# A change to a kernel

A Trainium2 kernel in Tile. Each change is traced through the code before it is run; then its result is given, and at the end why.

## The reference

~~~python
import jax, jax.numpy as jnp
from jax import lax
import numpy as np
D_MODEL = 1024
BATCH = 1
SEQ = 512
DEPTH = 1
D_CONV = D_MODEL // 2
CONV_W = 3
D_RWKV = D_MODEL // 2
HEAD_SIZE = 64
N_HEADS = D_RWKV // HEAD_SIZE
DECAY_LORA = 64
ICLR_LORA = 64
GATE_LORA = 128
GN_EPS = 64e-5
D_FF = 2816
RMS_EPS = 1e-6
COLS_A = 3 * D_CONV
COLS_B = 3 * D_RWKV + DECAY_LORA + ICLR_LORA + GATE_LORA
COLS_G = 2 * D_MODEL
COLS_IN = COLS_A + COLS_B + COLS_G
SPLIT_B = [D_RWKV, 2 * D_RWKV, 3 * D_RWKV, 3 * D_RWKV + DECAY_LORA, 3 * D_RWKV + DECAY_LORA + ICLR_LORA]
kernel_name = "hybrid_shortconv_rwkv7_macaron"
def rms_norm(x, g):
    xf = x.astype(jnp.float32)
    y = xf * lax.rsqrt(jnp.mean(xf * xf, axis=-1, keepdims=True) + RMS_EPS)
    return (y * g.astype(jnp.float32)).astype(x.dtype)
def swiglu(x, w_gate, w_up, w_down):
    return (jax.nn.silu(x @ w_gate) * (x @ w_up)) @ w_down
def token_shift(p):
    return jnp.pad(p, ((0, 0), (1, 0), (0, 0)))[:, :-1]
def causal_dwconv(u, w):
    return lax.conv_general_dilated(
        u, w[:, None, :].astype(u.dtype), window_strides=(1,),
        padding=[(CONV_W - 1, 0)], dimension_numbers=("NWC", "WIO", "NWC"),
        feature_group_count=u.shape[-1])
def wkv7_scan(r, w, k, v, a, b):
    bsz, _, h, n = r.shape
    def step(S, inp):
        r_t, w_t, k_t, v_t, a_t, b_t = inp
        sa = jnp.einsum("bhvk,bhk->bhv", S, a_t)
        S = S * w_t[:, :, None, :] + sa[..., None] * b_t[:, :, None, :] + v_t[..., None] * k_t[:, :, None, :]
        y = jnp.einsum("bhvk,bhk->bhv", S, r_t)
        return S, y
    xs = tuple(jnp.moveaxis(t, 1, 0) for t in (r, w, k, v, a, b))
    S0 = jnp.zeros((bsz, h, n, n), jnp.float32)
    _, ys = lax.scan(step, S0, xs)
    return jnp.moveaxis(ys, 0, 1)
def setup_inputs(seed: int = 0) -> dict:
    key = jax.random.key(seed)
    ks = iter(jax.random.split(key, 40))
    f32 = jnp.float32
    def nrm(shape, scale):
        return jax.random.normal(next(ks), shape, f32) * scale
    def gain(shape):
        return 1.0 + 0.01 * jax.random.normal(next(ks), shape, f32)
    L = DEPTH
    return {
        "x": jax.random.normal(next(ks), (BATCH, SEQ, D_MODEL), f32),
        "ffn1_norm": gain((L, D_MODEL)),
        "ffn1_w_gate": nrm((L, D_MODEL, D_FF), D_MODEL ** -0.5),
        "ffn1_w_up": nrm((L, D_MODEL, D_FF), D_MODEL ** -0.5),
        "ffn1_w_down": nrm((L, D_FF, D_MODEL), D_FF ** -0.5),
        "mix_norm": gain((L, D_MODEL)),
        "w_in": nrm((L, D_MODEL, COLS_IN), D_MODEL ** -0.5),
        "conv_w": nrm((L, CONV_W, D_CONV), CONV_W ** -0.5),
        "w_out_a": nrm((L, D_CONV, D_MODEL), D_CONV ** -0.5),
        "mu_b": jax.random.uniform(next(ks), (L, COLS_B), f32),
        "w0": nrm((L, D_RWKV), 0.5) - 0.5,
        "w_decay_up": nrm((L, DECAY_LORA, D_RWKV), 0.5 * DECAY_LORA ** -0.5),
        "a0": nrm((L, D_RWKV), 0.1),
        "w_iclr_up": nrm((L, ICLR_LORA, D_RWKV), ICLR_LORA ** -0.5),
        "w_gate_up": nrm((L, GATE_LORA, D_RWKV), GATE_LORA ** -0.5),
        "k_k": 0.85 + nrm((L, D_RWKV), 0.05),
        "k_a": 1.0 + nrm((L, D_RWKV), 0.05),
        "r_k": nrm((L, N_HEADS, HEAD_SIZE), 0.1),
        "ln_x_w": gain((L, D_RWKV)),
        "ln_x_b": nrm((L, D_RWKV), 0.01),
        "w_out_b": nrm((L, D_RWKV, D_MODEL), D_RWKV ** -0.5),
        "w_o": nrm((L, D_MODEL, D_MODEL), D_MODEL ** -0.5),
        "ffn2_norm": gain((L, D_MODEL)),
        "ffn2_w_gate": nrm((L, D_MODEL, D_FF), D_MODEL ** -0.5),
        "ffn2_w_up": nrm((L, D_MODEL, D_FF), D_MODEL ** -0.5),
        "ffn2_w_down": nrm((L, D_FF, D_MODEL), D_FF ** -0.5),
        "final_norm": gain((D_MODEL,)),
    }
def token_mixer(h, w_in, conv_w, w_out_a, mu_b, w0, w_decay_up, a0, w_iclr_up,
                w_gate_up, k_k, k_a, r_k, ln_x_w, ln_x_b, w_out_b, w_o):
    bsz, t, _ = h.shape
    f32 = jnp.float32
    p = h @ w_in
    pa, pb, pg = jnp.split(p, [COLS_A, COLS_A + COLS_B], axis=-1)
    b_gate, c_gate, u = jnp.split(pa, 3, axis=-1)
    y_a = (b_gate * causal_dwconv(c_gate * u, conv_w)) @ w_out_a
    pb = pb + (token_shift(pb) - pb) * mu_b
    r, k, v, xw, xa, xg = jnp.split(pb, SPLIT_B, axis=-1)
    w_log = -jax.nn.softplus(-(w0 + jnp.tanh(xw) @ w_decay_up)) - 0.5
    decay = jnp.exp(-jnp.exp(w_log.astype(f32)))
    iclr = jax.nn.sigmoid(a0 + xa @ w_iclr_up)
    g = jax.nn.sigmoid(xg) @ w_gate_up
    def heads(z):
        return z.astype(f32).reshape(bsz, t, N_HEADS, HEAD_SIZE)
    kk = heads(k * k_k)
    kk = kk / jnp.maximum(jnp.sqrt(jnp.sum(kk * kk, axis=-1, keepdims=True)), 1e-12)
    k = k * (1.0 + (iclr - 1.0) * k_a)
    rh, kh, vh, ah = heads(r), heads(k), heads(v), heads(iclr)
    y = wkv7_scan(rh, heads(decay), kh, vh, -kk, kk * ah)
    mu = jnp.mean(y, axis=-1, keepdims=True)
    var = jnp.mean(jnp.square(y - mu), axis=-1, keepdims=True)
    y = (y - mu) * lax.rsqrt(var + GN_EPS)
    y = (y * ln_x_w.astype(f32).reshape(N_HEADS, HEAD_SIZE)
         + ln_x_b.astype(f32).reshape(N_HEADS, HEAD_SIZE))
    y = y + jnp.sum(rh * kh * r_k.astype(f32), axis=-1, keepdims=True) * vh
    y = y.reshape(bsz, t, D_RWKV).astype(h.dtype)
    y_b = (y * g) @ w_out_b
    g_a, g_b = jnp.split(pg, 2, axis=-1)
    merged = jax.nn.sigmoid(g_a) * y_a + jax.nn.sigmoid(g_b) * y_b
    return merged @ w_o
def reference(x, ffn1_norm, ffn1_w_gate, ffn1_w_up, ffn1_w_down, mix_norm, w_in,
              conv_w, w_out_a, mu_b, w0, w_decay_up, a0, w_iclr_up, w_gate_up,
              k_k, k_a, r_k, ln_x_w, ln_x_b, w_out_b, w_o, ffn2_norm,
              ffn2_w_gate, ffn2_w_up, ffn2_w_down, final_norm):
    for l in range(DEPTH):
        x = x + 0.5 * swiglu(rms_norm(x, ffn1_norm[l]), ffn1_w_gate[l], ffn1_w_up[l], ffn1_w_down[l])
        x = x + token_mixer(rms_norm(x, mix_norm[l]), w_in[l], conv_w[l], w_out_a[l], mu_b[l],
                            w0[l], w_decay_up[l], a0[l], w_iclr_up[l], w_gate_up[l],
                            k_k[l], k_a[l], r_k[l], ln_x_w[l], ln_x_b[l], w_out_b[l], w_o[l])
        x = x + 0.5 * swiglu(rms_norm(x, ffn2_norm[l]), ffn2_w_gate[l], ffn2_w_up[l], ffn2_w_down[l])
    return rms_norm(x, final_norm)
_first_inputs = setup_inputs
def setup_inputs(seed=0):
    import zlib
    import numpy as np
    out = dict(_first_inputs(seed))
    spreads = {}
    factors = {'ffn1_norm': 8.0,
     'mix_norm': 5.644,
     'w_decay_up': 27.656,
     'a0': 5.055,
     'k_k': 64.0,
     'k_a': 3.816,
     'ln_x_w': 64.0,
     'ln_x_b': 64.0,
     'ffn2_norm': 64.0,
     'final_norm': 31.304,
     'w0': 8.0}
    for name, (base, spread) in spreads.items():
        noise = np.random.default_rng([zlib.crc32(name.encode()), seed]).standard_normal(out[name].shape)
        drawn = base * np.exp(spread * noise) if base else spread * noise
        out[name] = __import__('jax').numpy.asarray(drawn.astype(out[name].dtype))
    for name, factor in factors.items():
        out[name] = (out[name] * factor).astype(out[name].dtype)
    return out
_narrow_inputs = setup_inputs
def setup_inputs(seed=0):
    out = dict(_narrow_inputs(seed))
    wider = {'k_k': 12.0, 'ln_x_w': 12.0, 'ln_x_b': 12.0, 'ffn2_norm': 4.5, 'final_norm': 6.3}
    for name, times in wider.items():
        mean = out[name].mean()
        out[name] = (mean + times * (out[name] - mean)).astype(out[name].dtype)
    return out
_drawn_inputs = setup_inputs
def setup_inputs(seed=0):
    import zlib
    import numpy as np
    out = dict(_drawn_inputs(seed))
    spreads = {}
    factors = {}
    for name, (base, spread) in spreads.items():
        noise = np.random.default_rng([zlib.crc32(name.encode()), seed]).standard_normal(out[name].shape)
        drawn = base * np.exp(spread * noise) if base else spread * noise
        out[name] = __import__('jax').numpy.asarray(drawn.astype(out[name].dtype))
    for name, factor in factors.items():
        out[name] = (out[name] * factor).astype(out[name].dtype)
    return out
~~~

## The kernel

This version passes the check below. Parts that the changes do not touch are left out, as marked.

~~~python
import heapq
import re
from contextlib import ExitStack
import numpy as np
import concourse.bass as bass
import concourse.tile as tile
from concourse import mybir
from concourse._compat import with_exitstack
F32 = mybir.dt.float32
F32R = mybir.dt.float32r
AF = mybir.ActivationFunctionType
ALU = mybir.AluOpType
P = 128
S = 512
D = 1024
KT = D // P
DFF = 2816
FT = DFF // P
FJ = FT // 2
KH = KT // 2
HS = 64
NP = 4
NH = 8
NQ = S // P
CH = 64
NC = S // CH
# ... lines 27 to 33 stand in the diff
MIXER = steps("low", 1) + steps("key", 1) + steps("conv", 1) + steps("key", NP, 1) + steps("inv", 1) + steps("conv", NP, 1)
MIXER += steps("rec", NP) + steps("val", NP) + steps("lg", 1) + steps("pair", 2) + steps("ga", 2) + steps("pair", NP, 2)
MIXER += steps("ga", KT, 2) + steps("gb", KT)
UP = (0, 1, 5, 4, 6, 7, 3)
UP_ORDER = [(j, b) for j in range(EARLY) for b in UP[:2]] + [(j, b) for j in range(EARLY) for b in UP[2:]]
UP_ORDER += [(j, b) for j in range(EARLY, FJ) for b in UP]
DOWN_ORDER = (0, 2, 5, 4, 6, 3, 7)
VEC = {}
_o = 0
for _n, _c in (("ffn1_norm", 8), ("mu_b", 14), ("conv_w", 12), ("w0", 4), ("a0", 4),
               ("k_k", 4), ("k_a", 4), ("r_k", 4), ("ln_x_w", 4), ("ln_x_b", 4)):
    VEC[_n] = _o
    _o += _c
NVEC = _o
CST = {"ident": 0, "blk": 128, "strict": 256, "incl": 320, "scan": 384}
NCST = 384 + S
HC = NC // 2
class Part:
# ... lines 52 to 56 left out
    def keyed(self, key):
        return Part(self.tile, self.steps, self.arr, key)
    def keys(self):
        return self.key if isinstance(self.key, list) else [self.key]
    def meets(self, k):
        return k is None or self.key is None or k in self.keys()
    def bitcast(self, dt):
        return Part(self.tile, self.steps + (lambda ap: ap.bitcast(dt),), self.arr, self.key)
# ... lines 65 to 68 left out
    def rearrange(self, pat, **ax):
        left, right = [[g.strip("()").split() for g in re.findall(r"\([^)]*\)|\S+", side)] for side in pat.split("->")]
        dims = {}
        for g, n in zip(left, self.arr.shape):
            known = int(np.prod([ax.get(d, 1) for d in g]))
            for d in g:
                dims[d] = ax.get(d, n // known)
        flat = [d for g in left for d in g]
        a = self.arr.reshape([dims[d] for d in flat]).transpose([flat.index(d) for g in right for d in g])
        a = a.reshape([int(np.prod([dims[d] for d in g])) for g in right])
# ... lines 79 to 87 left out
class Slot:
    def __init__(self, pool, shape, dt, tag, name):
        self.pool, self.shape, self.dt, self.tag, self.name = pool, tuple(shape), dt, tag, name
        self.users, self.state, self.made, self.place, self.held = [], {}, None, None, {}
        self.psum, self.dram = tag == "ps", tag == "dram"
    def real(self):
        if self.made is None:
            self.made = self.pool.tile(list(self.shape), self.dt, tag=f"{self.tag}{self.place}" if self.place is not None else self.name, name=self.name)
        return self.made
TABLES = {AF.Silu: "silu", AF.Sigmoid: "sigmoid", AF.Tanh: "sigmoid", AF.Exp: "exp", AF.Sqrt: "sqrt"}
class Op:
    __slots__ = ("i", "ways", "deps", "outs", "left", "ready", "table", "end", "eng", "start", "port")
class Plan:
# ... lines 101 to 103 left out
    def spare(self, tag, ahead):
        return max([n for d, n in self.SPARE.get(tag, ()) if ahead > d], default=0)
# ... lines 106 to 115 left out
    def cost(eng, method, kw, out, parts):
        n = max([out.free] + [p.free for p in parts]) if eng != "PE" else out.free
# ... lines 118 to 126 left out
        if eng == "ACT":
            aps = sum(isinstance(kw.get(k), Part) for k in ("scale", "bias", "accum_out"))
            return (50 if parts and parts[0].tile.psum else 95) + n / 1.2 + 93 * aps
        if eng == "DVE":
            if method == "reciprocal":
                return 70 + 6.25 * n
            if method == "tensor_scalar" or (method == "tensor_copy" and not parts[0].tile.psum):
# ... lines 134 to 142 left out
    def add(self, ways, out, parts, extra=(), table=None):
        op = Op()
        op.port = sum(isinstance(p.tile, Slot) and not p.tile.psum and not p.tile.dram and p.free > 1 for p in parts)
        op.i, op.ways, op.table, op.outs = len(self.ops), ways, table, []
# ... lines 147 to 175 left out
    def order(self):
# ... lines 177 to 198 left out
        front, now, done = 0, 0.0, 0
# ... lines 200 to 316 left out
class Recorder:
# ... lines 318 to 320 left out
    def __getattr__(self, method):
        def record(*args, **kw):
# ... lines 323 to 326 left out
            out = kw.get("out", kw.get("ap"))
            extra = [kw["accum_out"]] if "accum_out" in kw else []
            parts = [v for k, v in kw.items() if isinstance(v, Part) and k not in ("out", "ap", "accum_out")]
            if method == "matmul" and not kw["start"]:
                parts.append(out)
            ways = {}
            for e in self.names:
                m = {"copy": "copy" if e == "ACT" else "tensor_copy"}.get(method, method)
# ... lines 335 to 344 left out
                some = out if isinstance(out, Part) else parts[0]
                ways[e] = (self.plan.cost(e, m, kw, some, parts), emit, size)
            if not isinstance(out, Part):
                hold = parts[0]
                return self.plan.add(ways, hold.keyed("dram"), parts, extra)
            return self.plan.add(ways, out, parts, extra, TABLES.get(kw.get("func")))
        return record
@with_exitstack
def layer_kernel(ctx: ExitStack, tc: tile.TileContext, xT, x, vecs, cst, gu1, dn1, win, wout, wo, gu2, dn2, lora, gateup, gmix, gff2, gfin, out):
    nc = tc.nc
    plan = Plan(tc, {"t2k": 61, "xh": 1, "xl": 1, "raw": 4, "whi": 4, "wlo": 4, "inv": 2, "ps": 8})
    V, A, G, T, Q = (Recorder(plan, e) for e in ("DVE", "ACT", "POOL", "PE", "SP"))
    VG = Recorder(plan, "DVE", "POOL")
# ... lines 358 to 360 left out
    wp = ctx.enter_context(tc.tile_pool(name="wp", bufs=1))
# ... lines 362 to 365 left out
    def t2k(name, shape=None, dt=F32):
        return Part(Slot(big, shape or [P, S], dt, "t2k", name))
    def wide(name):
        return Part(Slot(big, [P, S + 8], F32, "t2k", name))
    def psum(name="ps", shape=None):
        return Part(Slot(psp, shape or [P, S], F32, "ps", name))
# ... lines 372 to 380 left out
    one = fixed("one", [P, P])
# ... lines 382 to 385 left out
    scanm = cs[:, CST["scan"]:CST["scan"] + S]
    def mask4(which, rows):
        m = cs[rows, CST[which]:CST[which] + CH]
# ... lines 389 to 391 left out
    Q.dma_start(out=vec, in_=vecs)
    V.memset(eps_r, RMS_EPS)
    V.memset(eps_g, GN_EPS)
    V.tensor_scalar(out=omu, in0=vec[:, VEC["mu_b"]:VEC["mu_b"] + 14], scalar1=-1.0, scalar2=1.0, op0=ALU.mult, op1=ALU.add)
    G.memset(one, 1.0)
    warm = fixed("warm", [P, 1])
    A.activation(out=warm, in_=eps_r, func=AF.Identity)
    ps = psum("ps_warm")
    for _ in range(9):
        T.matmul(ps[:, 0:P], lhsT=one, rhs=one, start=True, stop=True)
    V.tensor_copy(out=ones_r, in_=one)
    V.tensor_scalar(out=oka, in0=vec[:, VEC["k_a"]:VEC["k_a"] + NP], scalar1=-1.0, scalar2=1.0, op0=ALU.mult, op1=ALU.add)
    stream = []
    def transfer(to, of, add):
        return lambda: G.dma_start(out=to, in_=of, max_dma_last_dim=8192, **({"accum_op": ALU.add} if add else {}))
    queue = []
    TURN = (0, 1, 2, 3, 4, 5, 9, 13)
    def staggered(groups):
        slots = [(8 * i + t, op) for i, g in enumerate(groups) for t, op in zip(TURN, g)]
        queue.extend(op for _, op in sorted(slots, key=lambda x: x[0]))
    def up_sums(name, w):
        got, groups = {}, []
        for j0 in range(0, FJ, 2):
            groups.append([])
            n = min(2, FJ - j0)
            f1, f2, f3, f4 = fs = [Part(Slot(dram, [n, P, D], F32, "dram", f"{name}{f}_{j0}")) for f in range(4)]
            for to, of, add in ((f1, 2, 0), (f3, 0, 0), (f2, 0, 0), (f4, 1, 0), (f1, 3, 1), (f3, 2, 1), (f2, f1, 1), (f4, f2, 1)):
                src = w[j0:j0 + n, of] if isinstance(of, int) else of
                groups[-1].append(transfer(to.rearrange("j p d -> p j d"), src.rearrange("j p d -> p j d"), add))
            for j in range(n):
                for f in range(4):
# ... lines 423 to 433 stand in the diff
                groups[-1].append(transfer(to, w[of, :, js] if isinstance(of, int) else of, add))
            for j in range(j0, j0 + n, 2):
                for f in range(4):
                    got[f, j] = fs[f][:, (j - j0) * S:min(j - j0 + 2, n) * S]
        staggered(groups)
        return got
# ... lines 440 to 451 stand in the diff
    def step_sums(n=1):
        for _ in range(n):
            nxt = next(summing, None)
            if nxt:
                at = len(plan.ops) - 1
                nxt().deps.add(at)
    for ft in range(FT):
        for gu in range(2):
            stream.append((gu1[ft, :, gu * D:(gu + 1) * D], D))
    down_stream(dn1, downs1)
    takes = {"low": lambda i: [24], "key": lambda i: [16 + i], "rec": lambda i: [12 + i], "val": lambda i: [20 + i], "lg": lambda i: [25],
             "conv": lambda i: [4 + i, 8 + i, i], "gb": lambda i: [34 + i]}
    for what, i in MIXER:
        if what == "ga":
            stream.append((win[26 + i], D))
            stream.append((wout[0, i // 2, :, (i % 2) * S:(i % 2 + 1) * S], S))
        else:
            for ct in takes.get(what, lambda i: [])(i):
# ... lines 470 to 477 stand in the diff
    pos = [0, 0]
    lo_eng = [V]
    def make(n, parts=1):
        new = []
        for src, w in stream[len(made):n]:
            raw = Part(Slot(wp, [P, D], F32, "raw", "raw"))
            hi = Part(Slot(wp, [P, D], F32R, "whi", "whi"))
            lo = Part(Slot(wp, [P, D], F32R, "wlo", "wlo"))
            new.append((src, w, raw, hi, lo))
            made.append((hi, lo))
        for i in range(parts):
            for src, w, raw, hi, lo in new:
                js = slice(i * w // parts, (i + 1) * w // parts)
                key = i if parts > 1 else None
                Q.dma_start(out=raw[:, js].keyed(key), in_=src[:, js])
                A.copy(out=hi[:, js].keyed(key), in_=raw[:, js].keyed(key))
                lo_eng[0].tensor_tensor(out=lo[:, js].keyed(key), in0=raw[:, js].keyed(key), in1=hi[:, js].keyed(key).bitcast(F32),
                                        op=ALU.subtract)
                yield
    def weights(ahead=2):
        i = pos[0]
        pos[0] += 1
        for _ in make(i + 1 + ahead):
            pass
        w = made[i]
        made[i] = None
        return w
    def mm3(ps, w, x, wsl, xsl, start, stop):
        whi, wlo = (t.keyed(wsl.start // (2 * P)) for t in w)
        xhi, xlo = x
        T.matmul(ps, lhsT=whi[:, wsl], rhs=xhi[:, xsl], start=start, stop=False)
        T.matmul(ps, lhsT=whi[:, wsl], rhs=xlo[:, xsl], start=False, stop=False)
        T.matmul(ps, lhsT=wlo[:, wsl], rhs=xhi[:, xsl], start=False, stop=stop)
    ALL = slice(0, S)
    def sl(i):
        return slice(i * P, (i + 1) * P)
    def operand():
        return Part(Slot(wp, [P, KT, S], F32R, "xh", "xh")), Part(Slot(wp, [P, KT, S], F32R, "xl", "xl"))
    def scaled(x_t, gcol, xg, kt):
        hi, lo = (t[:, kt].keyed(kt) for t in xg)
        A.activation(out=hi, in_=x_t, func=AF.Identity, scale=gcol)
        V.scalar_tensor_tensor(out=lo, in0=x_t, scalar=gcol, in1=hi.bitcast(F32), op0=ALU.mult, op1=ALU.subtract)
    def squares(x_t, acc, first):
        if first:
            A.activation(out=acc, in_=x_t, func=AF.Square)
        else:
            sq = t2k("sq")
            A.activation(out=sq, in_=x_t, func=AF.Square)
            G.tensor_tensor(out=acc, in0=acc, in1=sq, op=ALU.add)
    def split(t):
        hi = t2k("hi", dt=F32R)
        lo = t2k("lo", dt=F32R)
        AV.copy(out=hi, in_=t)
        VG.tensor_tensor(out=lo, in0=t, in1=hi.bitcast(F32), op=ALU.subtract)
        return hi, lo
    def total(mat, t):
        hi, lo = split(t)
        ps = psum("ps_sum")
        T.matmul(ps, lhsT=mat, rhs=hi, start=True, stop=False)
        T.matmul(ps, lhsT=mat, rhs=lo, start=False, stop=True)
        return ps
    def norm_rstd(acc):
        ps = total(ones_r, acc)
        rt = t2k("root")
        A.activation(out=rt, in_=ps, func=AF.Sqrt, scale=1.0 / D, bias=eps_r)
        rs = t2k("rstd")
        V.reciprocal(out=rs, in_=rt)
        return rs
    H = 2 * P
    def half_parts(t, half, eng):
        to = t2k("hp", [P, 2, 2 * P], F32R)
        src = t[:, half * H:half * H + H].keyed(half)
        A.copy(out=to[:, 0].keyed(0), in_=src)
        eng.tensor_tensor(out=to[:, 1].keyed(1), in0=src, in1=to[:, 0].keyed(0).bitcast(F32), op=ALU.subtract)
        return to[:, 0].keyed(0), to[:, 1].keyed(1)
    def gated(pair, rs):
        gg = t2k("gg")
        uu = t2k("uu")
        V.tensor_tensor(out=gg, in0=pair[0], in1=rs, op=ALU.mult)
        A.activation(out=gg, in_=gg, func=AF.Silu)
        V.tensor_tensor(out=uu, in0=pair[1], in1=rs, op=ALU.mult)
        V.tensor_tensor(out=gg, in0=gg, in1=uu, op=ALU.mult)
        return gg
    def ffn_up_raw(xg, xs, acc):
        hs, parts = [], []
        for ft in range(FT):
            pair = [psum("ps_gu") for _ in range(2)]
            ws = []
            for gu in range(2):
                ws.append(weights(2 if ft else 2 - gu))
                for kt in range(KT if ft else 0):
                    mm3(pair[gu], ws[gu], [t[:, kt].keyed(kt) for t in xg], sl(kt), ALL, kt == 0, kt == KT - 1)
            for kt in range(0 if ft else KT):
                for gu in range(2):
                    mm3(pair[gu], ws[gu], [t[:, kt].keyed(kt) for t in xg], sl(kt), ALL, kt == 0, kt == KT - 1)
            if ft == 0:
                for kt in range(KT):
                    squares(xs[kt], acc, kt == 0)
                rs = norm_rstd(acc)
            hs.append(gated(pair, rs))
            parts.append(half_parts(hs[-1], 0, G))
            if ft > 1:
                step_sums(2 if ft % 4 == 2 else 1)
        return list(zip(hs[::2], hs[1::2])), list(zip(parts[::2], parts[1::2]))
    SPLITS = 3
    split_left = [0]
    def channels(xg, ps, w):
        cols = [(0, NQ)]
        if split_left[0]:
            split_left[0] -= 1
            cols = [(0, 2), (2, NQ)]
        for a, b in cols:
            cs_ = slice(a * P, b * P)
            for kt in range(KT):
                x = [t[:, kt].keyed([(q, kt // 4) for q in range(a, b)]) for t in xg]
                mm3(ps[:, cs_], w, x, sl(kt), cs_, kt == 0, kt == KT - 1)
    def rstd_of(name, x3):
        ss = fixed(name, [P, 2])
        for hf in range(2):
            sq = t2k("sq")
            A.activation(out=sq, in_=x3[hf], func=AF.Square, accum_out=ss[:, hf:hf + 1].keyed(hf))
        V.tensor_tensor(out=ss[:, 0:1], in0=ss[:, 0:1], in1=ss[:, 1:2], op=ALU.add)
        A.activation(out=ss[:, 0:1], in_=ss[:, 0:1], func=AF.Sqrt, scale=1.0 / D, bias=eps_r)
        V.reciprocal(out=ss[:, 0:1], in_=ss[:, 0:1])
        return ss[:, 0:1]
    def renorm(name, q, x3, gain, xg, also=None):
        r_ = rstd_of(f"{name}{q}", x3)
        for hf in range(2):
            xn = t2k("xn")
            V.scalar_tensor_tensor(out=xn, in0=x3[hf], scalar=r_, in1=gain[hf], op0=ALU.mult, op1=ALU.mult)
            ps = psum("ps_xt").rearrange("p (k t) -> p k t", t=P)
            for j in range(4):
                T.transpose(out=ps[:, j], in_=xn[:, sl(j)], identity=ident)
            if also:
                also(q, hf, ps)
                if q >= 2 and hf == 0:
                    continue
# ... lines 615 to 641 stand in the diff
            t = t2k(name)
            Q.dma_start(out=t, in_=src[:, hf * S:(hf + 1) * S])
            out_.append(t)
        return out_
    def halve(t, form, q):
        for ks, hi, lo in form:
            hi, lo = (x[:, :, sl(q)].keyed((q, "t")) for x in (hi, lo))
            part = t.rearrange("p (k t) -> p k t", t=P)[:, ks]
            A.copy(out=hi, in_=part)
            V.tensor_tensor(out=lo, in0=part, in1=hi.bitcast(F32), op=ALU.subtract)
    def token_sums(xg):
        def tiles(i):
            whole = slice(0, KH)
            if i == 0:
                return [(whole, *(t[:, 0:KH, 2 * P:S] for t in xg))]
            if i == 1:
                return [(whole, *(Part(Slot(inv, [P, KH, 2 * P], F32R, "inv", f"tf{i}{part}")) for part in "hl"))]
            return [(slice(2 * k, 2 * k + 2), *(t2k(f"tf{i}{part}", [P, 2, 2 * P], F32R) for part in "hl")) for k in range(2)]
        forms = [tiles(i) for i in range(4)]
        kept, rest = {}, []
        def take(q, hf, ps):
            flat = ps.rearrange("p k t -> p (k t)")
            if q < 2:
                t = t2k("xt")
                A.copy(out=t, in_=flat)
# ... lines 667 to 669 left out
            if hf == 0:
                t1 = t2k("t1")
                V.tensor_tensor(out=t1, in0=kept[q, 0], in1=flat, op=ALU.subtract)
# ... lines 673 to 675 left out
            V.scalar_tensor_tensor(out=t2, in0=flat, scalar=-1.0, in1=kept[q], op0=ALU.mult, op1=ALU.subtract)
            rest.append(t2)
            if q == 1:
                for r in range(2):
                    halve(rest[r], forms[1], r)
        def later():
            for r in range(2):
                halve(kept[r], forms[0], r)
            for i in range(2):
                for r in range(2):
                    t = t2k("t34")
                    V.scalar_tensor_tensor(out=t, in0=rest[r], scalar=-1.0, in1=kept[r, i], op0=ALU.mult, op1=ALU.subtract)
                    halve(t, forms[2 + i], r)
        return forms, take, later
    def block(ps, w, gu, x, start):
        half = slice(gu * H, gu * H + H)
        for k in range(KH):
            to = ps if start and k == 0 and gu == 0 else ps.keyed(gu)
            wsl = slice(gu * S + k * P, gu * S + (k + 1) * P)
            whi, wlo = w
            xhi, xlo = x(k)
            T.matmul(to[:, half], lhsT=whi[:, wsl], rhs=xhi, start=start and k == 0 and gu == 0, stop=False, skip_group_check=True)
            T.matmul(ps[:, half].keyed(gu), lhsT=whi[:, wsl], rhs=xlo, start=False, stop=False, skip_group_check=True)
            T.matmul(ps[:, half].keyed(gu), lhsT=wlo[:, wsl], rhs=xhi, start=False, stop=k == KH - 1, skip_group_check=True)
    def ffn_up(xg, forms, later):
        def plain(kb, tb):
            return lambda k: [t[:, kb * KH + k, tb * H:tb * H + H].keyed([(2 * tb, kb), (2 * tb + 1, kb)]) for t in xg]
        def formed(i):
            def at(k):
                for ks, hi, lo in forms[i]:
                    if ks.start <= k < ks.stop:
                        return [t[:, k - ks.start].keyed([(0, "t"), (1, "t")]) for t in (hi, lo)]
            return at
        reads = {0: plain(0, 0), 1: plain(1, 0), 5: formed(1), 6: formed(2), 4: formed(0), 3: formed(3), 7: plain(1, 1)}
        at = {}
        hs, parts = [], []
        for j, b in UP_ORDER:
# ... lines 713 to 716 left out
            name = {1: "ps_wc", 4: "ps_ww", 7: "ps_ww"}.get(b, "ps_wx")
            if name not in now:
                now[name] = psum(name)
            w = weights()
# ... lines 721 to 725 left out
            if b in (0, 5, 4):
                t = t2k("wq")
                A.copy(out=t, in_=now[name])
                now[b] = [t[:, gu * H:gu * H + H] for gu in range(2)]
            elif b in (1, 6, 7):
                to, half, with_ = {1: (top, 0, 0), 6: (low_, 1, 4), 7: (top, 1, 5)}[b]
                for gu in range(2):
                    V.tensor_tensor(out=to[gu][:, half * H:half * H + H].keyed(half), in0=ps[gu], in1=now[with_][gu], op=ALU.add)
            else:
                A.activation(out=low_[0][:, 0:H].keyed(0), in_=ps[0], func=AF.Silu, scale=-1.0)
                A.copy(out=low_[1][:, 0:H].keyed(0), in_=ps[1])
                A.activation(out=low_[0][:, H:S].keyed(1), in_=low_[0][:, H:S].keyed(1), func=AF.Silu, scale=-1.0)
                V.scalar_tensor_tensor(out=low_[0], in0=low_[0], scalar=-1.0, in1=low_[1], op0=ALU.mult, op1=ALU.mult)
            if b == 7:
                A.activation(out=top[0], in_=top[0], func=AF.Silu)
                V.tensor_tensor(out=top[0], in0=top[0], in1=top[1], op=ALU.mult)
            if b == 3:
                hs.append((top[0], low_[0]))
# ... lines 744 to 750 stand in the diff
            (ha, hb) = hs[j]
            return [t[:, h * H:h * H + H].keyed(h) for t in (ha, hb) for h in range(2)]
        def form(j, b):
            a, c, bb, d = quarters(j)
            if b == 5:
                V.tensor_tensor(out=c, in0=d, in1=c, op=ALU.subtract)
                V.scalar_tensor_tensor(out=a, in0=c, scalar=-1.0, in1=a, op0=ALU.mult, op1=ALU.subtract)
                return half_parts(hs[j][0], 0, VG)
            if b == 4:
                return half_parts(hs[j][0], 1, VG)
            if b == 6:
                t = t2k("e3")
                V.scalar_tensor_tensor(out=t[:, 0:H].keyed(0), in0=a, scalar=-1.0, in1=d, op0=ALU.mult, op1=ALU.subtract)
                return half_parts(t, 0, VG)
            if b == 3:
                V.scalar_tensor_tensor(out=bb, in0=a, scalar=-1.0, in1=bb, op0=ALU.mult, op1=ALU.subtract)
                return half_parts(hs[j][1], 0, VG)
# ... lines 768 to 778 stand in the diff
                hhi, hlo = x[j]
                whi, wlo = w
                js = slice(j % 2 * S, j % 2 * S + S)
# ... lines 782 to 799 stand in the diff
                if ends:
                    done(r + (0 if b == 3 else 2))
    xs, xg = [], operand()
    first = make(2, KT // 2)
    for kt in range(KT):
        x_t = t2k(f"x{kt}")
        Q.dma_start(out=x_t, in_=xT[kt])
        xs.append(x_t)
        for _ in range(0 if kt % 2 else 2):
            next(first)
        scaled(x_t, col("ffn1_norm", kt), xg, kt)
    acc = t2k("acc")
    hs, parts = ffn_up_raw(xg, xs, acc)
    Q.dma_start(out=cs, in_=cst)
    V.tensor_copy(out=blk_r, in_=blk)
    gain = halves("gmix", gmix)
    res = []
    for q in range(NQ):
        res.append([])
        for hf in range(2):
            t_ = t2k("xr")
            Q.dma_start(out=t_, in_=x[q * P:(q + 1) * P, hf * S:(hf + 1) * S])
            res[q].append(t_)
    xg = operand()
    x1d = Part(Slot(dram, [2 * NQ, P, S], F32, "dram", "x1d"))
    def first_done(q):
        for hf in range(2):
            Q.dma_start(out=x1d.keyed(2 * q + hf)[2 * q + hf], in_=res[q][hf])
        renorm("sa", q, res[q], gain, xg)
    ffn_down(hs, parts, res, first_done)
    lo_eng[0] = V
    lw = t2k("lw")
    Q.dma_start(out=lw, in_=lora)
    gw = t2k("gw")
    Q.dma_start(out=gw, in_=gateup)
    split_left[0] = SPLITS
    def project():
        w = weights()
        ps = psum("ps_in")
        channels(xg, ps, w)
        step_sums()
        return ps
    def shifted(i, name):
        ps = project()
        o = t2k(name)
        A.activation(out=o, in_=ps, func=AF.Identity, scale=omu[:, i:i + 1])
        V.scalar_tensor_tensor(out=o[:, 1:S], in0=ps[:, 0:S - 1], scalar=col("mu_b", i), in1=o[:, 1:S], op0=ALU.mult, op1=ALU.add)
# ... lines 847 to 857 left out
    def low(_):
        ld = shifted(12, "ld")
        A.activation(out=ld[0:HS], in_=ld[0:HS], func=AF.Tanh)
        wl, xl = split(lw), split(ld)
        rows = (slice(0, HS), slice(HS, P))
        for p in range(NP):
            pp = [psum("ps_lora") for _ in rows]
            for i, j in ((0, 0), (0, 1), (1, 0)):
                for ps, r in zip(pp, rows):
                    T.matmul(ps, lhsT=wl[i][r, sl(p)], rhs=xl[j][r], start=i + j == 0, stop=i == 1)
            for ps, to, name, bias in zip(pp, (sig_w, iclr), ("sigw", "iclr"), ("w0", "a0")):
# ... lines 869 to 871 left out
        for p in range(NP):
            c_ = t2k("cum")
            V.tensor_tensor_scan(out=c_, data0=scanm, data1=sig_w[p], initial=0.0, op0=ALU.mult, op1=ALU.add)
            l_ = wide("lam").rearrange("p (c t) -> p c t", t=CH + 1)
            V.memset(l_[:, :, 0:1], 1.0)
            A.activation(out=l_[:, :, 1:CH + 1], in_=ch3(c_), func=AF.Exp, scale=-DECAY_C)
# ... lines 878 to 880 left out
            A.activation(out=i_, in_=c_, func=AF.Exp, scale=DECAY_C)
            ilam.append(i_)
    def removal_key(p):
        k_ = shifted(4 + p, "k")
        kk = t2k("kk")
        A.activation(out=kk, in_=k_, func=AF.Identity, scale=col("k_k", p))
        sq = t2k("sq")
        A.activation(out=sq, in_=k_, func=AF.Square, scale=col("k_k", p))
        ps = total(blk_r, sq)
        rt = t2k("root")
        A.activation(out=rt, in_=ps, func=AF.Sqrt)
        V.tensor_scalar(out=rt, in0=rt, scalar1=1e-12, scalar2=None, op0=ALU.max)
        V.reciprocal(out=rt, in_=rt)
        V.tensor_tensor(out=kk, in0=kk, in1=rt, op=ALU.mult)
        ar.append([t2k("ar", [P, 2, HC, CH]) for _ in range(2)])
        bk.append([t2k("bk", [P, HC, 2, CH]) for _ in range(2)])
        b_ = t2k("bh")
        G.tensor_tensor(out=b_, in0=iclr[p], in1=ilam[p], op=ALU.mult)
        for hf in range(2):
# ... lines 900 to 902 left out
        A.activation(out=iclr[p], in_=iclr[p], func=AF.Identity, scale=col("k_a", p), bias=oka[:, p:p + 1])
        G.tensor_tensor(out=k_, in0=k_, in1=iclr[p], op=ALU.mult)
        for hf in range(2):
# ... lines 906 to 926 left out
        V.transpose(out=ln.rearrange("p i j -> p (i j)"), in_=dg.rearrange("p s t -> p t s"))
# ... lines 928 to 938 left out
        V.transpose(out=uo.rearrange("p s i -> p i s"), in_=wi)
        un = Part(Slot(wp, [P, 32, 32], F32, "raw", "un"))
        V.transpose(out=un.rearrange("p s j -> p j s"), in_=wi.rearrange("p i j -> p j i"))
# ... lines 942 to 970 left out
        V.scalar_tensor_tensor(out=bf[p], in0=r_, scalar=col("r_k", p), in1=bf[p], op0=ALU.mult, op1=ALU.mult)
        for hf in range(2):
# ... lines 973 to 976 left out
        ps = total(blk_r, bf[p])
        V.tensor_tensor(out=bf[p], in0=ps, in1=v_, op=ALU.mult)
# ... lines 979 to 981 left out
        A.activation(out=lg, in_=lg, func=AF.Sigmoid)
        lgs.extend((split(gw), split(lg)))
    def pair(p):
# ... lines 985 to 989 left out
        ps = psum("ps_x").rearrange("p (q c) -> p q c", c=P)
# ... lines 991 to 995 left out
        ps = psum("ps_x").rearrange("p (q c) -> p q c", c=P)
# ... lines 997 to 999 left out
        V.tensor_reduce(out=mean, in_=ps.rearrange("p q (e v) -> p q e v", v=HS), axis=mybir.AxisListType.X, op=ALU.add)
        V.tensor_scalar(out=mean, in0=mean, scalar1=1.0 / HS, scalar2=None, op0=ALU.mult)
        for hf in range(2):
# ... lines 1003 to 1008 left out
        for hf in range(2):
# ... lines 1010 to 1019 left out
        for e in range(2):
            for c in range(NC):
                hf, j = c // HC, c % HC
                T.matmul(pk[CH * (c % 2):CH * (c % 2) + CH, e, c // 2, :], lhsT=tak[hf][hi_h, e, j, :].keyed(e),
                         rhs=xx[e][hf][hi_h, j, cols_[1 - e]].keyed(f"v{c % 2}"), start=True, stop=True)
        for e in range(2):
            A.copy(out=rhs[e][:, :, cols_[1 - e]].keyed("v"), in_=pk[:, e])
        for hf in range(2):
            ps = psum("ps_x").rearrange("p (q c) -> p q c", c=P)
            for j in range(HC):
                T.transpose(out=ps[:, j], in_=bk[p][hf][:, j].rearrange("p i t -> p (i t)"), identity=ident)
            for e in range(2):
                AV.copy(out=rr[e][hf][:, :, CH:P].keyed("k"), in_=ps[:, :, cols_[e]])
        for e in range(2):
            h = 2 * p + e
            kr, vr = cols_[e], cols_[1 - e]
            pq = psum("ps_pq").rearrange("p (q x) -> p q x", x=P)
            for q in range(NQ):
                T.matmul(pq[:, q, :], lhsT=ubd[h][:, q, :], rhs=rhs[e][:, q, :], start=True, stop=True)
            for hf in range(2):
                for c in range(2):
                    AV.copy(out=xx[e][hf][lo_h, c:HC:2, :].keyed(f"p{c}"), in_=pq[CH * c:CH * c + CH, 2 * hf:2 * hf + 2, :])
            fe[h] = []
            for hf in range(2):
                ps = psum("ps_f").rearrange("p (c x) -> p c x", x=P)
                for j in range(HC):
                    T.matmul(ps[:, j, :], lhsT=xx[e][hf][:, j, :], rhs=rr[e][hf][:, j, :], start=True, stop=True)
                f_ = t2k("fe", [P, HC, P])
                V.tensor_tensor(out=f_[kr, :, 0:CH].keyed("f"), in0=ps[kr, :, 0:CH], in1=ar[p][hf][kr, 1], op=ALU.add)
                V.tensor_tensor(out=f_[kr, :, CH:P].keyed("e"), in0=ps[kr, :, CH:P],
                                in1=ident[kr, kr].unsqueeze(1).broadcast_to([HS, HC, HS]), op=ALU.add)
                A.copy(out=f_[vr].keyed("v"), in_=ps[vr])
# ... lines 1052 to 1056 left out
        for c in range(NC - 1):
            for e in range(2):
                h = 2 * p + e
                kr = slice(HS * e, HS * e + HS)
                ps = psum("ps_s")
                T.matmul(ps[kr, 0:HS], lhsT=fe[h][c // HC][:, c % HC, CH:P], rhs=si[h][:, c, :].keyed(c), start=True, stop=True)
                A.activation(out=si[h][kr, c + 1, :].keyed(c + 1), in_=ps[kr, 0:HS], func=AF.Copy, scale=lamc[kr, p, c:c + 1])
        ps = psum("ps_y")
        for c in range(NC):
            for e in range(2):
                h = 2 * p + e
                T.matmul(ps[cols_[e], c * CH:c * CH + CH], lhsT=si[h][:, c, :].keyed(c), rhs=fe[h][c // HC][:, c % HC, 0:CH],
                         start=True, stop=True)
        sq = t2k("sq")
        A.activation(out=sq, in_=ps, func=AF.Square)
        y_ = t2k("y")
        V.tensor_copy(out=y_, in_=ps)
        pv = total(blk_r, sq)
        rt = t2k("root")
        A.activation(out=rt, in_=pv, func=AF.Sqrt, scale=1.0 / HS, bias=eps_g)
        V.reciprocal(out=rt, in_=rt)
        V.tensor_tensor(out=y_, in0=y_, in1=rt, op=ALU.mult)
        A.activation(out=y_, in_=y_, func=AF.Identity, scale=col("ln_x_w", p), bias=col("ln_x_b", p))
        V.tensor_tensor(out=y_, in0=y_, in1=bon[p], op=ALU.add)
        ps = psum("ps_g")
        mm3(ps, lgs[0], lgs[1], sl(p), ALL, True, True)
        V.tensor_tensor(out=y_, in0=y_, in1=ps, op=ALU.mult)
        ys.append(split(y_))
    def conv(p):
        ps = project()
        c_ = t2k("c")
        A.copy(out=c_, in_=ps)
        ps = project()
        cu = wide("cu")
        V.memset(cu[:, 0:2], 0.0)
        V.tensor_tensor(out=cu[:, 2:S + 2], in0=ps, in1=c_, op=ALU.mult)
        ps = project()
        o_ = t2k("conv")
        A.activation(out=o_, in_=cu[:, 0:S], func=AF.Identity, scale=col("conv_w", p))
        V.scalar_tensor_tensor(out=o_, in0=cu[:, 1:S + 1], scalar=col("conv_w", 4 + p), in1=o_, op0=ALU.mult, op1=ALU.add)
        V.scalar_tensor_tensor(out=o_, in0=cu[:, 2:S + 2], scalar=col("conv_w", 8 + p), in1=o_, op0=ALU.mult, op1=ALU.add)
        V.tensor_tensor(out=o_, in0=o_, in1=ps, op=ALU.mult)
        hi = t2k("chi", dt=F32R)
        lo = t2k("clo", dt=F32R)
        A.copy(out=hi, in_=o_)
        G.tensor_tensor(out=lo, in0=o_, in1=hi.bitcast(F32), op=ALU.subtract)
        cv.append((hi, lo))
    def gate(name):
        ps = project()
        g_ = t2k(name)
        A.activation(out=g_, in_=ps, func=AF.Sigmoid)
        return g_
    def gate_a(dt):
        g_ = gate("ga")
        w = weights()
        ps = psum("ps_oa")
        for kt in range(4):
            mm3(ps, w, cv[kt], sl(kt), ALL, kt == 0, kt == 3)
        V.tensor_tensor(out=g_, in0=g_, in1=ps, op=ALU.mult)
        ma.append(g_)
    def gate_b(dt):
        mb.append(gate("gb"))
    does = {"low": low, "key": removal_key, "inv": inverse, "rec": receptance, "val": value, "lg": gate_low, "pair": pair, "conv": conv,
            "ga": gate_a, "gb": gate_b}
    for what, i in MIXER:
        does[what](i)
        if what == "pair":
            step_sums(2)
    ms = []
    for dt in range(KT):
        if dt % 2 == 0:
            w = weights()
        ps = psum("ps_ob")
        for kt in range(4):
            mm3(ps, w, ys[kt], sl((dt % 2) * 4 + kt), ALL, kt == 0, kt == 3)
# ... lines 1132 to 1142 stand in the diff
    for q in range(NQ):
        res.append([])
        for hf in range(2):
            t_ = t2k("x2")
            Q.dma_start(out=t_, in_=x1d.keyed(2 * q + hf)[2 * q + hf])
            res[q].append(t_)
# ... lines 1149 to 1161 stand in the diff
    for q in range(NQ):
        res.append([])
        for hf in range(2):
            t_ = t2k("x3")
            Q.dma_start(out=t_, in_=x2d.keyed(2 * q + hf)[2 * q + hf])
            res[q].append(t_)
    def last(q):
        og = []
        for hf in range(2):
            o_ = t2k("o")
            V.tensor_tensor(out=o_, in0=res[q][hf], in1=gain[hf], op=ALU.mult)
            og.append(o_)
        r_ = rstd_of(f"sc{q}", res[q])
        A.activation(out=og[0], in_=og[0], func=AF.Copy, scale=r_)
        V.tensor_scalar(out=og[1], in0=og[1], scalar1=r_, scalar2=None, op0=ALU.mult)
        for hf in range(2):
            Q.dma_start(out=out[q * P:(q + 1) * P, hf * S:(hf + 1) * S], in_=og[hf])
    ffn_down(hs, parts, res, last)
    plan.issue()
def _layout(np, inp):
# ... lines 1182 to 1184 left out
    o["xT"] = f["x"][0].T.reshape(KT, P, S)
    o["x"] = f["x"][0]
    def cols(v):
        return v.reshape(-1, P).T
    o["vecs"] = np.concatenate([cols(w["ffn1_norm"]), cols(w["mu_b"]), cols(w["conv_w"]),
                                cols(w["w0"]), cols(w["a0"]), cols(w["k_k"]), cols(w["k_a"]), cols(w["r_k"]),
                                cols(w["ln_x_w"]), cols(w["ln_x_b"])], axis=1)
    i = np.arange(P)
    row, cl = i[:, None], i[None, :]
    same = row // CH == cl // CH
    blocks = [row == cl, same, (row % CH < cl)[:, :CH], (row % CH <= cl)[:, :CH],
              np.broadcast_to((np.arange(S) % CH != 0)[None, :], (P, S))]
    o["cst"] = np.concatenate([np.broadcast_to(b, (P, b.shape[1])) for b in blocks], axis=1).astype(np.float32)
    def gu(g, u):
        s = np.stack([g, u])
        return s.reshape(2, KT, P, FT, P).transpose(3, 2, 0, 1, 4).reshape(FT, P, 2 * D)
    o["gu1"] = gu(w["ffn1_w_gate"], w["ffn1_w_up"])
# ... lines 1202 to 1208 stand in the diff
        o["dn" + n] = w[f"ffn{n}_w_down"].reshape(FJ, 2, P, 2, S).transpose(1, 3, 2, 0, 4).reshape(4, P, FJ * S)
    o["lora"] = np.concatenate([w["w_decay_up"], w["w_iclr_up"]], axis=0)
    o["gateup"] = w["w_gate_up"]
    for n, g in (("gmix", w["mix_norm"]), ("gff2", w["ffn2_norm"]), ("gfin", f["final_norm"])):
        o[n] = np.broadcast_to(g[None, :], (P, D))
    return {k: np.ascontiguousarray(v) for k, v in o.items()}
_INS = ["xT", "x", "vecs", "cst", "gu1", "dn1", "win", "wout", "wo", "gu2", "dn2", "lora", "gateup", "gmix", "gff2", "gfin"]
def kernel(**inputs):
    import numpy as _np
    import concourse.bacc as _bacc
    from concourse.bass_utils import run_bass_kernel_spmd as _run
    nc = _bacc.Bacc("TRN2", target_bir_lowering=False, num_devices=1, dynamic_dma_scratch_size=1024)
# ... lines 1221 to 1226 left out
    args.append(nc.dram_tensor("out_0_dram", (S, D), F32, kind="ExternalOutput").ap())
# ... lines 1228 to 1231 left out
    return got.reshape(1, S, D)
~~~

## The check

Each version is built for the chip and then run in the instruction-level simulator with its race detector on. The run must end, and the outputs must be finite and agree with the reference within bounds. A version can fail by a data race, a semaphore race, a deadlock, NaN or inf, wrong values, a read of memory that it has not written, or a refusal by the build. The simulator fills memory that was never written with NaN and refuses most reads of bytes that still belong to an earlier tile. Tile gives a tile its slot at its first write; tiles of one tag take their slots in the order in which the code first writes them, while other ready work may be reordered; a deadlock over slots is found when the kernel is built. The race detector takes semaphore waits and drains, with what follows from them, as order. Queue order serves between TensorE's matmuls and transposes, except in the row-tile case below; on another engine it does not order a compute instruction's write after an earlier compute instruction's read, whatever the distance. It also counts as data races, when nothing orders them, two engines on one PSUM bank and 32-partition quadrant, reads included; two matmuls from different row tiles of one tiling mode into one bank and quadrant; and two Pool instructions in which different Q7 cores both read or both write the same 16 partitions, the cores being counted from each operand's start partition. A wait on an engine's compute instruction covers its earlier compute instructions. Most reads of SBUF or PSUM bytes last written under another tensor's name are refused, padding included.

## Change 1, to the kernel above

~~~diff
--- before.py
+++ after.py
@@ -27,7 +27,6 @@
 RMS_EPS = 1e-6
 GN_EPS = 64e-5
 DECAY_C = 0.6065306597126334
-TAIL = 3
 EARLY = 3
 def steps(what, n, first=0):
     return [(what, i) for i in range(first, n)]
@@ -423,11 +422,11 @@
                     got[f, j0 + j] = fs[f][j]
         staggered(groups)
         return got
-    def down_sums(name, w):
+    def down_sums(name, w, nj=FJ):
         got, groups = {}, []
-        for j0 in range(0, FJ, 4):
+        for j0 in range(0, nj, 4):
             groups.append([])
-            n = min(4, FJ - j0)
+            n = min(4, nj - j0)
             js = slice(j0 * S, (j0 + n) * S)
             f1, f2, f3, f4 = fs = [Part(Slot(dram, [P, n * S], F32, "dram", f"{name}{f}_{j0}")) for f in range(4)]
             for to, of, add in ((f1, 0, 0), (f3, 3, 0), (f2, 0, 0), (f4, 2, 0), (f1, 1, 1), (f3, 1, 1), (f2, f3, 1), (f4, f2, 1)):
@@ -440,12 +439,13 @@
     def up_stream(w, ups):
         for j, b in UP_ORDER:
             stream.append((w[j, b] if b < 4 else ups[b - 4, j], D))
-    def down_stream(w, downs):
+    def down_stream(w, downs, nj=FJ):
         for b in DOWN_ORDER:
-            for j in range(0, FJ, 2):
-                n = min(2, FJ - j) * S
+            for j in range(0, nj, 2):
+                n = min(2, nj - j) * S
                 stream.append((w[b, :, j * S:j * S + n] if b < 4 else downs[b - 4, j], n))
     downs1 = down_sums("d1s", dn1)
+    outs = down_sums("os", wo, KH)
     ups2 = up_sums("us", gu2)
     downs2 = down_sums("ds", dn2)
     summing = iter(queue)
@@ -470,8 +470,7 @@
                 stream.append((win[ct], D))
     for d2 in range(KT // 2):
         stream.append((wout[1, d2], D))
-    for kt in range(KT):
-        stream.append((wo[kt], D))
+    down_stream(wo, outs, KH)
     up_stream(gu2, ups2)
     down_stream(dn2, downs2)
     made = []
@@ -615,27 +614,6 @@
             hi, lo = (t[:, 4 * hf:4 * hf + 4, sl(q)].keyed((q, hf)) for t in xg)
             A.copy(out=hi, in_=ps)
             V.tensor_tensor(out=lo, in0=ps, in1=hi.bitcast(F32), op=ALU.subtract)
-    def rows(hs, done):
-        n = len(hs)
-        accs = [[psum("ps_o") for _ in range(2)] for _ in range(NQ)]
-        def one_row(ft, q, w, halves):
-            hhi, hlo = hs[ft]
-            whi, wlo = w
-            for lh, r, k in ((hhi, whi, 0), (hhi, wlo, 1), (hlo, whi, 2)):
-                for hf in halves:
-                    T.matmul(accs[q][hf], lhsT=lh[:, sl(q)], rhs=r[:, hf * S:(hf + 1) * S],
-                             start=ft == 0 and k == 0, stop=ft == n - 1 and k == 2)
-        for ft in range(n - TAIL):
-            w = weights()
-            for q in range(NQ):
-                one_row(ft, q, w, (0, 1))
-            step_sums()
-        tail = [weights(0) for ft in range(n - TAIL, n)]
-        for q in range(NQ):
-            for hf in range(2):
-                for i in range(TAIL):
-                    one_row(n - TAIL + i, q, tail[i], (hf,))
-            done(q, accs[q])
     def halves(name, src):
         out_ = []
         for hf in range(2):
@@ -744,7 +722,9 @@
                 parts.append([half_parts(t, 0, G) for t in hs[-1]])
                 step_sums()
         return hs, parts
-    def ffn_down(hs, parts, res, done):
+    def ffn_down(hs, parts, res, done, scale=0.5):
+        nj = len(hs)
+        nt = 2 + nj % 2
         banks = {n: [psum(n) for _ in range(2)] for n in ("ps_dx", "ps_dv", "ps_dw")}
         forms = {0: [a for a, b in parts], 2: [b for a, b in parts]}
         def quarters(j):
@@ -768,11 +748,11 @@
             return half_parts(hs[j][1], 1, VG)
         def onto(q, hf, ps, sign):
             x = res[q][hf]
-            V.scalar_tensor_tensor(out=x, in0=ps, scalar=0.5 * sign, in1=x, op0=ALU.mult, op1=ALU.add)
+            V.scalar_tensor_tensor(out=x, in0=ps, scalar=scale * sign, in1=x, op0=ALU.mult, op1=ALU.add)
         adds = {0: [(0, 0, 1)], 2: [(0, 0, 1)], 5: [(0, 1, -1)], 4: [(2, 1, -1)], 6: [(2, 1, -1)], 3: [(0, 1, -1)], 7: [(2, 0, 1)]}
         for b in DOWN_ORDER:
             ps = banks[{2: "ps_dv", 4: "ps_dw", 3: "ps_dw"}.get(b, "ps_dx")]
-            x = forms.get(b) or [None] * FJ
+            x = forms.get(b) or [None] * nj
             def one(j, w, rs):
                 if x[j] is None:
                     x[j] = form(j, b)
@@ -782,18 +762,18 @@
                 for r in rs:
                     for k, (lh, rh) in enumerate(((hhi, whi), (hhi, wlo), (hlo, whi))):
                         T.matmul(ps[r], lhsT=lh[:, sl(r)], rhs=rh[:, js], start=b in (0, 2, 4) and j == 0 and k == 0,
-                                 stop=j == FJ - 1 and k == 2, skip_group_check=True)
+                                 stop=j == nj - 1 and k == 2, skip_group_check=True)
             ends = b in (3, 7)
-            for j in range(FJ - TAIL if ends else FJ):
+            for j in range(nj - nt if ends else nj):
                 if j % 2 == 0:
                     w = weights()
                 one(j, w, range(2))
             step_sums()
             if ends:
-                tail = [weights() for _ in range(2)]
+                tail = [weights() for _ in range(0, nt, 2)]
                 for r in range(2):
-                    for j in range(FJ - TAIL, FJ):
-                        one(j, tail[(j - FJ + TAIL) // 2], [r])
+                    for j in range(nj - nt, nj):
+                        one(j, tail[(j - nj + nt) // 2], [r])
             for r in range(2):
                 for q, hf, sign in adds[b]:
                     onto(q + r, hf, ps[r], sign)
@@ -1132,11 +1112,7 @@
         m_ = t2k("m")
         V.tensor_tensor(out=m_, in0=ps, in1=mb[dt], op=ALU.mult)
         V.tensor_tensor(out=m_, in0=m_, in1=ma[dt], op=ALU.add)
-        hi = t2k("mhi", dt=F32R)
-        lo = t2k("mlo", dt=F32R)
-        A.copy(out=hi, in_=m_)
-        V.tensor_tensor(out=lo, in0=m_, in1=hi.bitcast(F32), op=ALU.subtract)
-        ms.append((hi, lo))
+        ms.append(m_)
     lo_eng[0] = V
     gain = halves("gff2", gff2)
     res = []
@@ -1149,13 +1125,12 @@
     xg = operand()
     x2d = Part(Slot(dram, [2 * NQ, P, S], F32, "dram", "x2d"))
     forms, take, later = token_sums(xg)
-    def mixed(q, ps):
-        for hf in range(2):
-            x2 = res[q][hf]
-            V.tensor_tensor(out=x2, in0=ps[hf], in1=x2, op=ALU.add)
-            Q.dma_start(out=x2d.keyed(2 * q + hf)[2 * q + hf], in_=x2)
+    def mixed(q):
+        for hf in range(2):
+            Q.dma_start(out=x2d.keyed(2 * q + hf)[2 * q + hf], in_=res[q][hf])
         renorm("sb", q, res[q], gain, xg, take)
-    rows(ms, mixed)
+    ms = list(zip(ms[::2], ms[1::2]))
+    ffn_down(ms, [[half_parts(t, 0, VG) for t in two] for two in ms], res, mixed, 1.0)
     hs, parts = ffn_up(xg, forms, later)
     gain = halves("gfin", gfin)
     res = []
@@ -1202,7 +1177,7 @@
     o["win"] = w["w_in"].reshape(KT, P, 42, P).transpose(2, 1, 0, 3).reshape(42, P, D)
     wab = np.stack([w["w_out_a"], w["w_out_b"]])
     o["wout"] = wab.reshape(2, 4, P, 4, 2, P).transpose(0, 3, 2, 4, 1, 5).reshape(2, 4, P, D)
-    o["wo"] = w["w_o"].reshape(KT, P, D)
+    o["wo"] = w["w_o"].reshape(KH, 2, P, 2, S).transpose(1, 3, 2, 0, 4).reshape(4, P, KH * S)
     g2 = np.stack([w["ffn2_w_gate"], w["ffn2_w_up"]]).reshape(2, 2, KH, P, FJ, 2, P)
     o["gu2"] = g2.transpose(4, 5, 1, 3, 0, 2, 6).reshape(FJ, 4, P, D)
     for n in "12":
~~~

### Trace

1. The hunks, in order.
 - `TAIL` goes.
 - `down_sums` and `down_stream` take `nj`. `outs = down_sums("os", wo, KH)` is queued between `downs1` and `ups2`, with new DRAM buffers `os0_0` to `os3_0`, each [128, 2048].
 - The eight `wo[kt]` stream entries become `down_stream(wo, outs, KH)`.
 - `rows` goes, with its eight `ps_o` banks and its `step_sums()` calls.
 - `ffn_down` takes `scale`, `nj`, `nt`.
 - The `mhi`/`mlo` tiles (t2k) go; `ms` holds eight plain `m` tiles.
 - `mixed(q)` only stores `res` and calls `renorm`; `ffn_down(ms, ...)` replaces `rows`.
 - `wo` is laid out as (4, 128, 4*512).

2. Layout of `wo`. The row index is j*256 + e*128 + p and the column is h*512 + s. `reshape(KH, 2, P, 2, S).transpose(1, 3, 2, 0, 4)` gives block 2e+h, partition p, column j*512+s. This is the `dn` form with 4 in place of 11. `ms[::2]` zipped with `ms[1::2]` gives pair j = (m 2j, m 2j+1), matching e = 0, 1. This closes.

3. Loop bounds of `ffn_down`. With nj=11, nt=3: the body takes j=0..7 with weights at 0, 2, 4, 6; `range(0, 3, 2)` gives two tail weights, and (j-8)//2 is 0, 0, 1 for j=8, 9, 10. That is the old behaviour. With nj=4, nt=2: the body takes j=0, 1 with one weight; the tail has one weight, and (j-2)//2 is 0 for j=2, 3. The stream has two entries per b, and two are taken. `stop=j == nj - 1` falls on j=3. Stream and consumer agree.

4. Result and scale. `onto` adds `1.0 * sign * ps` to `res`, which holds x1 reloaded from `x1d`. The wo product has gain 1, where the FFN has 0.5, so the scale is right. `done` comes for q=0, 1 after b=3 and for q=2, 3 after b=7. By then q=0, 1 have both halves: hf 0 from b=0, 2 and hf 1 from b=5, 3. For q=2, 3, b=2 and b=0 add only to q=r at hf 0, while b=5, 4, 6 and 7 follow the same table as in the first FFN. The order 0, 1, 2, 3 suits `take`, which reads `kept[q, 0]` of the earlier rows.

5. PSUM and SBUF. `ffn_down` holds at most six banks of the eight and leaves at least two for `ps_xt`, where `rows` held eight accumulators. `accs` go and no other bank is added. For t2k, sixteen `mhi`/`mlo` tiles are replaced by eight `m` tiles and eight `hp` tiles. Each `hp` is 2*256*4 = 2048 bytes, the size of a slot. Later forms are made as earlier ones fall out of use. The slot placement lines of Plan are left out, but the count does not grow at the start.

6. Is each DRAM sum recorded before the weight load that reads it? `summing = iter(queue)` is advanced only by `step_sums`, and `make` reads whatever has been recorded so far. Queue lengths: `downs1` has three groups (j0 = 0, 4, 8) of 8, so 24. `outs` has one group, 8. `ups2` has six groups, 48. `downs2` has 24. Cumulative ends are 24, 32, 80, 104. Before the change they were 24, 72, 96.

7. Calls, in order.
 - `ffn_up_raw`: ft=2..21 is 20 calls, with one extra at 2, 6, 10, 14, 18: 25.
 - First `ffn_down`: seven values of b, so 32. `outs` is just complete.
 - Mixer: one per `project`. The 42 column tiles of `win` (low 1, key 4, conv 12, rec 4, val 4, lg 1, ga 8, gb 8) give 74. Four pairs with `step_sums(2)` give 82. `ups2` (80) is complete before `ffn_up`.
 - wo `ffn_down`: seven, so 89. The old `rows` gave KT - TAIL = 5, so 87.
 - `ffn_up`: `step_sums()` stands beside `parts.append` under `if b == 3`, once for each of 11 j, so 100. Before, this reached 98, which covered 96. Lines 713-716 and 721-725 are left out; the printed lines show no other call.

8. So the queue is four transfers short when the second FFN's `ffn_down` begins. Which four? `staggered` sorts 8*i + TURN. For group 2 (j0=8, n=3) the slots are 16, 17, 18, 19, 20, 21, 25, 29; group 1 ends with 17 and 21. The sorted tail is 21 (group 1, op 8), 21 (group 2, op 6), 25 (group 2, op 7), 29 (group 2, op 8). As transfers:
 - 101: group 1 `(f4, f2, 1)`
 - 102: group 2 `(f3, 1, 1)`
 - 103: group 2 `(f2, f3, 1)`
 - 104: group 2 `(f4, f2, 1)`

9. When are they needed? `DOWN_ORDER` is 0, 2, 5, 4, 6, 3, 7, and `downs[b - 4, j]` makes b=5 read f2. In the last `ffn_down`, b=0 ends with transfer 101 and b=2 with 102. Then b=5 takes six weights, j=0, 2, 4, 6, 8, 10. `weights()` calls `make(i + 1 + 2)`, so taking j=4 already loads j=8, and j=6 loads j=10. Even with no prefetch, both loads lie within b=5, while `step_sums()` comes after its loop. Transfer 103 is recorded only after b=5 has been issued.

10. What do those loads see? f2 of group 2 was filled by `(f2, 0, 0)`, op 3 at slot 18, so it was written and is finite: plain block 0. The sum with f3 is missing. Dependencies are taken from recording order, so the late accumulate is a write after the read. The load is therefore ordered, with the old contents; neither NaN nor an unordered access comes of it.

11. Effect. For j=8, 9, 10, the b=5 product uses block 0 instead of the combined block. `adds[5]` puts it in quarter (0, 1), and the bank `ps_dx` carries it on into b=6, 3 and 7. Three of eleven K pairs (768 of 2816 rows) get a wrong factor of weight size, and x3 feeds `final_norm`. This is far above rounding.

12. The other late sums. Transfer 104 (f4) follows b=4, and b=7 reads f4 last, so it is in time. Transfer 101 is also in time. Transfer 102 (f3) precedes b=6. For wo, `outs` is complete at 32, before the mixer. Only f2 of group 2 is stale.

13. Weighing. The wo rewrite is algebraically and structurally sound by steps 2 to 5. The eight added transfers are met by only two added `step_sums` calls, where the slack was two. The shortfall of four makes b=5 of the last down projection read an unfinished sum on every schedule. The forecast is finite, wrong values; the remaining doubt is a call in the unprinted lines of `ffn_up`.

Verdict before the run: it gives wrong values (chance of passing: 9 in 100).

### Result

The version gave wrong values.

~~~text
output 0 (1, 512, 1024): relative error 6.539e-01 (under 2e-2 is asked for); farthest at (0, 6, 750): -48.8254280090332 for 77.61798858642578
~~~

## Trying a fix

Steps 6 to 11 found this fault. The relative error 6.539e-01 of output 0 fits it, and the farthest element (0, 6, 750) lies in quarter (0, 1), which `adds[5]` feeds. A repair must supply four more `step_sums` calls before the last `ffn_down`; the four `pair` stages can give them.

~~~diff
--- before.py
+++ after.py
@@ -1102,5 +1102,5 @@
         does[what](i)
         if what == "pair":
-            step_sums(2)
+            step_sums(3)
     ms = []
     for dt in range(KT):
~~~

Four pairs now record twelve transfers: 32 after the first `ffn_down`, 86 after the mixer, 93 after the wo product, 104 after `ffn_up`. That is the whole queue, so every sum precedes its load, with no slack. No tile is added. The DRAM sums only move earlier in recording order, though three in a row may shift the schedule; a race or slot fault from that is the small remaining risk. Chance of passing: 89 in 100.

The patched version passed the check.

The pass confirms that the late sum was the fault; the patched version was not run on a chip. The patch cures it and keeps the whole change. It records more than needed: "four more `step_sums` calls" is false, since one would record transfer 103 after b=2, and so is "with no slack", since three are spare. One extra call in `ffn_down` before b=5 would also serve. The hunks were tested together, none alone.

## Why change 1 failed

The rule comes from the code: a load depends only on transfers already recorded, and `step_sums` alone records them. Before the change, 98 were asked for ahead of the last `ffn_down` against 96 in the queue, which kept the f2 loads correct. The stale load is wrong in the program itself, so a chip would give wrong values too.

The trace in hindsight. Steps 6 to 9 decided it, and the recount agrees.

Step 11 is false in "the bank `ps_dx` carries it on into b=6, 3 and 7": b=3 maps to `ps_dw`, so the bank carries the error into b=6 and b=7 only.

Step 7 rested on left-out lines of `ffn_up`. The failing result and the pass of the patched version fit its count. Step 5 left slot placement open; the failing version ran to its end with values, so it met no slot deadlock, and neither did the patched version.

To carry over. When a change adds entries to a queue that is drained by calls scattered through the code, or removes some of those calls, recount both totals at every reader, including readers of entries queued behind the new ones.
